# A change to a kernel

A Trainium2 kernel in Tile. Each change is traced through the code before it is run; then its result is given, and at the end why.

## The inputs

From the reference program:

~~~python
D_MODEL = 1024
BATCH = 1
SEQ = 256
DEPTH = 2
HEAD_DIM = 64
ROPE_THETA = 10000.0
NORM_EPS = 1e-6
N_BRANCH = 4
BRANCH_W = 4 * HEAD_DIM
A_HEADS = 4
A_BLOCK = 256
A_TOPK = 3
B_HEADS = 4
B_CMP_LEN = 32
B_CMP_STRIDE = 16
B_CMP_HIDDEN = 256
B_SLC_LEN = 64
B_SLC_TOPN = 16
B_WINDOW = 512
C_HEADS = 4
D_HEADS = 4
D_PATTERNS = ((128, 1), (512, 4), (2048, 16))
GATHER_QBLOCK = 32
DENSE_QBLOCK = 128
IN_SIZES = (
    BRANCH_W, BRANCH_W, BRANCH_W, BRANCH_W,
    BRANCH_W, 6 * HEAD_DIM, BRANCH_W, 3 * B_HEADS,
    3 * BRANCH_W, BRANCH_W,
    3 * len(D_PATTERNS) * D_HEADS * HEAD_DIM, BRANCH_W,
    N_BRANCH * D_MODEL,
)
IN_WIDTH = sum(IN_SIZES)
kernel_name = 'hybrid_moba_nsa_stickbreak_dilated'
_drawn_inputs = setup_inputs
def setup_inputs(seed: int = 0) -> dict:
    key = jax.random.key(seed)
    ks = jax.random.split(key, 9)
    f32 = jnp.float32
    x = jax.random.normal(ks[0], (BATCH, SEQ, D_MODEL), f32)
    norm_w = 1.0 + 0.02 * jax.random.normal(ks[1], (DEPTH, D_MODEL), f32)
    w_in = jax.random.normal(ks[2], (DEPTH, D_MODEL, IN_WIDTH), f32) * D_MODEL ** -0.5
    nsa_cmp_pos = 0.02 * jax.random.normal(ks[3], (DEPTH, 2, B_CMP_LEN, HEAD_DIM), f32)
    nsa_cmp_w1 = jax.random.normal(ks[4], (DEPTH, 2, B_CMP_LEN * HEAD_DIM, B_CMP_HIDDEN), f32) * (B_CMP_LEN * HEAD_DIM) ** -0.5
    nsa_cmp_w2 = jax.random.normal(ks[5], (DEPTH, 2, B_CMP_HIDDEN, HEAD_DIM), f32) * B_CMP_HIDDEN ** -0.5
    w_up = jax.random.normal(ks[6], (DEPTH, N_BRANCH, BRANCH_W, D_MODEL), f32) * BRANCH_W ** -0.5
    w_out = jax.random.normal(ks[7], (DEPTH, D_MODEL, D_MODEL), f32) * D_MODEL ** -0.5
    final_norm_w = 1.0 + 0.02 * jax.random.normal(ks[8], (D_MODEL,), f32)
    return {'x': x, 'norm_w': norm_w, 'w_in': w_in, 'nsa_cmp_pos': nsa_cmp_pos,
            'nsa_cmp_w1': nsa_cmp_w1, 'nsa_cmp_w2': nsa_cmp_w2, 'w_up': w_up,
            'w_out': w_out, 'final_norm_w': final_norm_w}
def setup_inputs(seed=0):
    import zlib
    import numpy as np
    out = dict(_drawn_inputs(seed))
    spreads = {}
    factors = {'norm_w': 4.807, 'nsa_cmp_pos': 8.0, 'final_norm_w': 2.994}
    for name, (base, spread) in spreads.items():
        noise = np.random.default_rng([zlib.crc32(name.encode()), seed]).standard_normal(out[name].shape)
        drawn = base * np.exp(spread * noise) if base else spread * noise
        out[name] = __import__('jax').numpy.asarray(drawn.astype(out[name].dtype))
    for name, factor in factors.items():
        out[name] = (out[name] * factor).astype(out[name].dtype)
    return out
~~~

## The kernel

This version passes the check below. Parts that the changes do not touch are left out, as marked.

~~~python
from contextlib import ExitStack
import concourse.bass as bass
import concourse.tile as tile
from concourse import mybir
from concourse._compat import with_exitstack
F32 = mybir.dt.float32
F32R = mybir.dt.float32r
AF = mybir.ActivationFunctionType
ALU = mybir.AluOpType
S = 256
D = 1024
L = 2
HD = 64
KT = D // 128
NEG = -1e30
RAW_BUFS = 4
W_BUFS = 6
WMAX = 1072
N_QKV = 16
N_P1 = 6
# ... lines 21 to 35 stand in the diff
            it.append(("U", (i, c), 1))
    it += [("N", "o0", 2), ("N", "o1", 2), ("N2", ("o2", "o3"), 4)]
    return it
def chunk_cols():
    c = {"bq": COL["qb"], "aq": COL["qa"], "ak": COL["ka"], "av": COL["va"], "ga": COL["ga"],
         "gb": COL["gb"], "gc": COL["gc"], "gd": COL["gd"],
         "cq": COL["qc"], "ck": COL["kc"], "cv": COL["vc"]}
    for g in range(3):
# ... lines 44 to 53 stand in the diff
    vec = nc.vector
    act = nc.scalar.activation
    def sb(name, shape, dt=F32):
        return pool.tile(shape, dt, name=name)
    class Ring:
        def __init__(self, name, n, shape, dt=F32, p=pool):
            self.free = [p.tile(shape, dt, name=f"{name}{i}") for i in range(n)]
        def get(self):
            return self.free.pop(0)
        def put(self, t):
            self.free.append(t)
    iden = sb("iden", [128, 128])
    cosT = sb("cosT", [128, 2, 64])
    sinT = sb("sinT", [128, 2, 64])
    masks = sb("masks", [128, 5, 384])
    cmask = sb("cmask", [128, 2, 2, 16])
    pe = sb("pe", [128, L, 32])
    w2k = sb("w2k", [128, L, 2, 128])
    w2v = sb("w2v", [128, L, 2, 64])
    mhalf = sb("mhalf", [128, 1])
    zero = sb("zero", [128, 1])
    xt = sb("xt", [128, 2, D])
    hh = [sb(f"hh{i}", [128, KT, S], F32R) for i in range(2)]
    hl = [sb(f"hl{i}", [128, KT, S], F32R) for i in range(2)]
    wid = [sb(f"wid{i}", [128, 2, S]) for i in range(4)]
    widh = sb("widh", [128, 2, S], F32R)
    widl = sb("widl", [128, 2, S], F32R)
    ss = sb("ss", [128, 2, 5])
    rstd = sb("rstd", [128, 2])
    ms = sb("ms", [128, 2])
    hc = sb("hc", [64, 256])
    pc = sb("pc", [128, 2, 4, 32])
# ... lines 86 to 92 stand in the diff
    wh = Ring("wh", W_BUFS, [128, WMAX], F32R)
    wl = Ring("wl", W_BUFS, [128, WMAX], F32R)
    qkv = Ring("qkv", N_QKV, [128, 512])
# ... lines 96 to 102 stand in the diff
    psS = Ring("psS", 2, [128, 512], F32, psum)
    psT = Ring("psT", 2, [128, 512], F32, psum)
    psO = psum.tile([128, 2, S], F32, name="psO")
    done = set()
    def rot(ring):
        t = ring.get()
        ring.put(t)
        return t
    items = []
    for l in range(L):
        for kind, name, n in layer_items():
            items.append((l, kind, name, n))
    halves = []
    half_src = {}
    n_reg = 0
    for l, kind, name, n in items:
        for j in range(n):
            if kind == "K":
                src, size = w_kvb[l, j], WMAX
            elif kind == "U":
                src, size = w_up[l, name[0], name[1]], 512
            else:
# ... lines 125 to 189 stand in the diff
        vec.tensor_reduce(out=ms[:, tt:tt + 1], in_=ss[:, tt, :], op=ALU.add, axis=mybir.AxisListType.X)
        nc.gpsimd.tensor_tensor(out=rstd[:, tt:tt + 1], in0=ms[:, tt:tt + 1], in1=mhalf, op=ALU.pow)
    def norm_scaled(tt, j, nw):
        t = qkv.get()
        vec.scalar_tensor_tensor(out=t, in0=xt[:, tt, 512 * j:512 * j + 512], scalar=rstd[:, tt:tt + 1],
                                 in1=nw[:, 512 * j:512 * j + 512], op0=ALU.mult, op1=ALU.mult)
        return t
    def norm_T(tt, j, t, l):
        b = rot(psT)
        for k in range(4):
            nc.tensor.transpose(b[:, 128 * k:128 * k + 128], t[:, 128 * k:128 * k + 128], iden)
        qkv.put(t)
        bv = b.rearrange("p (k t) -> p k t", k=4)
        o = slice(4 * j, 4 * j + 4), slice(128 * tt, 128 * tt + 128)
        nc.scalar.copy(hh[0][:, o[0], o[1]], bv)
        vec.tensor_tensor(out=hl[0][:, o[0], o[1]], in0=bv, in1=hh[0][:, o[0], o[1]].bitcast(F32),
                          op=ALU.subtract)
    def norm_a(tt, nw):
        norm_rstd(tt)
        return [norm_scaled(tt, j, nw) for j in range(2)]
    def norm_b(tt, ts, l):
        for j in range(2):
# ... lines 212 to 218 stand in the diff
            hi = his[h0 + k // 4][:, (k % 4) * w:(k % 4 + 1) * w]
            lo = los[h0 + k // 4][:, (k % 4) * w:(k % 4 + 1) * w]
            a, b = lhi[:, k, 128 * tt:128 * tt + 128], llo[:, k, 128 * tt:128 * tt + 128]
# ... lines 222 to 233 stand in the diff
        T = len(tts)
        t0 = tts[0]
        vec.tensor_tensor(out=t1[:, :n].rearrange("p (t h d) -> p t h d", t=T, h=nh),
                          in0=src.rearrange("p (t h d) -> p t h d", t=T, h=nh),
                          in1=cosT[:, t0:t0 + T, :].unsqueeze(2).to_broadcast([128, T, nh, 64]), op=ALU.mult)
        for i, tt in enumerate(tts):
            m = nh * 64
            vec.tensor_tensor(
                out=t2[:, i * m:(i + 1) * m].rearrange("p (h u d) -> p h u d", h=nh, u=2),
                in0=src[:, i * m:(i + 1) * m].rearrange("p (h u d) -> p h u d", h=nh, u=2)[:, :, ::-1, :],
# ... lines 244 to 249 stand in the diff
            for tt in range(2):
                nc.tensor.transpose(b[:, 256 * p + 128 * tt:256 * p + 128 * tt + 128],
                                    t[:, 256 * tt + 128 * p:256 * tt + 128 * p + 128], iden)
        copy_to(eng, dst, b)
    T_ = {}
    def post_rope(l, name, bank):
        t1, t2 = ropes(bank, 4, (0, 1))
        r = None
        if name == "bq":
            r = qkv.get()
            nc.scalar.copy(r, bank)
# ... lines 261 to 278 stand in the diff
        nc.scalar.copy(q, bank)
# ... lines 280 to 285 stand in the diff
        t = rope.get()
        act(out=t, in_=bank, func=AF.Tanh, scale=0.5)
        vec.scalar_tensor_tensor(out=wid[i].rearrange("p a b -> p (a b)"), in0=t, scalar=1.0, in1=bank,
                                 op0=ALU.add, op1=ALU.mult)
# ... lines 290 to 295 stand in the diff
        ts = []
        k = qkv.get()
        kt = qkv.get()
        kv = kt.rearrange("p (t s u d) -> p t s u d", t=2, s=2, u=2)
        for tt in range(2):
# ... lines 301 to 303 left out
            vec.tensor_tensor(
# ... lines 305 to 307 left out
                op=ALU.add)
            rope.put(t1)
# ... lines 310 to 316 stand in the diff
                nc.tensor.transpose(b[:, 256 * s + 128 * tt:256 * s + 128 * tt + 128],
                                    kt[:, 256 * tt + 128 * s:256 * tt + 128 * s + 128], iden)
        nc.scalar.copy(k, b)
# ... lines 320 to 326 stand in the diff
        bv = bank[:, 0:256].rearrange("p (b m u) -> p u m b", m=8, u=2)
        for br in range(2):
# ... lines 329 to 337 left out
        for br in range(2):
            xv = xk[:, 240 * br:240 * br + 240].rearrange("p (m b) -> p m b", b=15)
            c = 64 * br
            nc.scalar.copy(Xs[:, :, c:c + 15], xv)
            vec.tensor_tensor(out=Xs[:, :, c + 32:c + 47], in0=xv, in1=Xs[:, :, c:c + 15].bitcast(F32),
# ... lines 343 to 348 stand in the diff
        r, c = 32 * br, 64 * br
# ... lines 350 to 357 stand in the diff
        t_, u_ = t[0:64, 0:256], u[0:64, 0:256]
        nc.scalar.activation(out=t_, in_=hc, func=AF.Square)
        vec.tensor_scalar(out=t_, in0=t_, scalar1=0.044715, scalar2=1.0, op0=ALU.mult, op1=ALU.add)
        vec.tensor_tensor(out=t_, in0=t_, in1=hc, op=ALU.mult)
# ... lines 362 to 368 stand in the diff
        p1.put(u)
# ... lines 370 to 404 stand in the diff
        vec.reciprocal(out=m2[:, 0:8], in_=m1[:, 0:8])
        m2v = m2[:, 0:8].rearrange("p (a h) -> p a h", a=2)
        vec.tensor_tensor(out=m2v, in0=m2v, in1=sg[:, :, 0:4], op=ALU.mult)
        vec.tensor_tensor(out=pc[:, :, :, 0:16], in0=tv, in1=m2v.unsqueeze(3).to_broadcast([128, 2, 4, 16]), op=ALU.mult)
# ... lines 409 to 421 stand in the diff
        mm(b[:, 128:384], q[r:r + 64, qo + 128:qo + 256], k[r:r + 64, ko:ko + 256], start=True, stop=True)
        return b
    def score(b, p, g, mk, acc, first):
        for i, (c0, c1) in enumerate(((0, 128), (128, 384))):
# ... lines 426 to 430 left out
        pv = p[:, 0:384 * G].rearrange("p (g c) -> p g c", g=G)
        o = 2 * (G - 1)
        for i, (c0, c1) in enumerate(((0, 128), (128, 384))):
            act(out=pv[:, :, c0:c1], in_=pv[:, :, c0:c1], func=AF.Exp, bias=acc[:, o + i:o + i + 1], scale=-1.0,
                accum_out=acc[:, 8 + i:9 + i])
        vec.reciprocal(out=acc[:, 10:12], in_=den)
        if gate is not None:
            vec.tensor_tensor(out=acc[:, 10:12], in0=acc[:, 10:12], in1=gate, op=ALU.mult)
        for i, (c0, c1) in enumerate(((0, 128), (128, 384))):
# ... lines 440 to 453 left out
    def close_branch(l, i, scale):
        vec.scalar_tensor_tensor(out=wid[i].rearrange("p a b -> p (a b)"), in0=psO.rearrange("p a b -> p (a b)"),
                                 scalar=scale, in1=wid[i].rearrange("p a b -> p (a b)"), op0=ALU.mult, op1=ALU.mult)
        done.add((l, "wid", i))
    def vslice(v, tt, o):
# ... lines 459 to 477 stand in the diff
        b = mm_S(q, k, o, o, r)
# ... lines 479 to 489 stand in the diff
        if h == 3:
            qkv.put(q), qkv.put(k), qkv.put(v)
        yield from finish_head(l, 0, h, 1.0, NEXT[0])
    def head_b(l, h):
        q, k, v = T_[l, "bq"], T_[l, "bk"], T_[l, "bv"]
        r, o = 64 * (h % 2), 256 * (h // 2)
        ps, accs = [], []
        for s in range(2):
            b = mm_S(q, k, o, 256 * s, r)
            p, acc = p1.get(), small.get()
            score(b, p, 0, 0, acc, True)
# ... lines 501 to 516 stand in the diff
        for s in range(2):
            mm_PV(h, v[:, 64 * s:64 * s + 64], v[:, 128 + 64 * s:128 + 64 * s + 64], pts[s], False, s == 1)
            ptr.put(pts[s])
        if h == 3:
            qkv.put(q), qkv.put(k), qkv.put(v)
        yield from finish_head(l, 1, h, 1.0, NEXT[1])
    def head_c(l, h):
        q, k, v = T_[l, "cq"], T_[l, "ck"], T_[l, "cv"]
        r, o = 64 * (h % 2), 256 * (h // 2)
        b = mm_S(q, k, o, o, r)
        t, m, c = p1.get(), p1.get(), p1.get()
        vec.tensor_tensor(out=t[:, 0:384], in0=b[:, 0:384], in1=masks[:, 4, :], op=ALU.add)
        act(out=t[:, 0:384], in_=t[:, 0:384], func=AF.Tanh, scale=0.0625)
        vec.tensor_scalar(out=m[:, 0:384], in0=t[:, 0:384], scalar1=-0.5, scalar2=0.5, op0=ALU.mult, op1=ALU.add)
        nc.gpsimd.memset(c[:, 128:129], 1.0)
        nc.gpsimd.memset(c[:, 386:387], 1.0)
        for d0, n, c0 in ((0, 128, 0), (128, 256, 130)):
            vec.tensor_tensor_scan(out=c[:, c0:c0 + n][:, ::-1], data0=m[:, d0:d0 + n][:, ::-1],
                                   data1=zero.to_broadcast([128, n]), initial=1.0, op0=ALU.mult, op1=ALU.add)
        for d0, n, c0 in ((0, 128, 0), (128, 256, 130)):
# ... lines 537 to 546 stand in the diff
        if h == 3:
            qkv.put(q), qkv.put(k), qkv.put(v)
        yield from finish_head(l, 2, h, 0.5, NEXT[2])
    def head_d(l, h):
        r, o = 64 * (h % 2), 256 * (h // 2)
        p, acc = pd.get(), small.get()
        for g in range(3):
# ... lines 554 to 568 stand in the diff
            mm_PV(h, vslice(v, 0, 64 * h), vslice(v, 1, 64 * h), pts[g], g == 0, g == 2)
            ptr.put(pts[g])
        if h == 3:
            for g in range(3):
# ... lines 573 to 579 stand in the diff
    yacc = {}
    def post_merge(l, i, c, bank):
        t = tm.get()
# ... lines 583 to 591 stand in the diff
        for m in range(2):
            o = bank[:, 256 * m:256 * m + 256]
            for k in range(2):
                a, b = hi[:, k, 128 * m:128 * m + 128], lo[:, k, 128 * m:128 * m + 128]
# ... lines 596 to 607 stand in the diff
            y = yacc[c]
            vec.scalar_tensor_tensor(out=tf, in0=tf, scalar=1.0, in1=bank, op0=ALU.add, op1=ALU.mult)
# ... lines 610 to 616 left out
    def post_out(l, c, tt, bank):
        xs = xt[:, tt, 256 * c:256 * c + 256]
# ... lines 619 to 649 stand in the diff
                for j in range(2):
                    bank = pp.get()
# ... lines 652 to 683 left out
        elif kind == "W1":
# ... lines 685 to 688 left out
            def work():
                Xs = hh[1].rearrange("p a b -> p (a b)").rearrange("p (m c) -> p m c", c=128)
                for k in range(4):
# ... lines 692 to 697 stand in the diff
            bank = pp.get()
# ... lines 699 to 701 left out
        elif kind == "U":
            i, c = name
# ... lines 704 to 709 stand in the diff
        post_out(l, c, tt, bank)
        if c == 3:
# ... lines 712 to 787 stand in the diff
def _pack(inputs):
    import numpy as np
    w_in = np.asarray(inputs["w_in"])
    w1 = np.asarray(inputs["nsa_cmp_w1"])
# ... lines 792 to 803 left out
        for kind, name, n in layer_items():
# ... lines 805 to 831 left out
    pos = np.arange(S, dtype=f)
# ... lines 833 to 848 left out
    w2k = np.concatenate([w2[0], w2[0]], axis=-1)
    nw = np.concatenate([np.asarray(inputs["norm_w"]), np.asarray(inputs["final_norm_w"])[None]], axis=0)
# ... lines 851 to 857 left out
def kernel(**inputs):
# ... lines 859 to 866 left out
    for name in _INS:
        a = _np.ascontiguousarray(packed[name])
        arrays[f"{name}_dram"] = a
        args.append(nc.dram_tensor(f"{name}_dram", a.shape, _mybir.dt.from_np(a.dtype), kind="ExternalInput").ap())
    args.append(nc.dram_tensor("out_0_dram", (S, D), _mybir.dt.float32, kind="ExternalOutput").ap())
# ... lines 872 to 875 left out
~~~

## The check

Each version is built for the chip and then run in the instruction-level simulator with its race detector on. The run must end, and the outputs must be finite and agree with the reference within bounds. A version can fail by a data race, a semaphore race, a deadlock, NaN or inf, wrong values, a read of memory that it has not written, or a refusal by the build. The simulator fills memory that was never written with NaN and refuses most reads of bytes that still belong to an earlier tile. Tile gives a tile its slot at its first write; tiles of one tag take their slots in the order in which the code first writes them, while other ready work may be reordered; a deadlock over slots is found when the kernel is built.

## Change 1, to the kernel above

~~~diff
--- before.py
+++ after.py
@@ -21,15 +21,17 @@
 COL = dict(qa=0, ka=256, va=512, ga=768, qb=1024, kvb=1280, gb=1664, nsa=1920,
            qc=1932, kc=2188, vc=2444, gc=2700, qd=2956, kd=3724, vd=4492, gd=5260, merge=5516)
 def layer_items():
+    w1 = [("W1", (b, j), 1) for b in range(2) for j in range(4)]
+    ds = [("N", f"d{n}{g}", 2) for g in range(3) for n in "qkv"]
+    ts = [("T", "cq", 2), ("T", "ck", 2), ("N", "cv", 2), ("T", "gb", 2), ("T", "gc", 2), ("T", "gd", 2)]
     it = [("N2", ("bq", "aq"), 4), ("N", "ak", 2), ("N", "av", 2), ("T", "ga", 2), ("K", "bkv", 2),
           ("T1", "kcvc", 1)]
-    w1 = [("W1", (b, j), 1) for b in range(2) for j in range(4)]
-    ds = [("N", f"d{n}{g}", 2) for g in range(3) for n in "qkv"]
     for j in range(9):
-        it.append(ds[j])
+        if j < 6:
+            it.append(ts[j])
         if j < 8:
             it.append(w1[j])
-    it += [("T", "gb", 2), ("T", "cq", 2), ("T", "ck", 2), ("N", "cv", 2), ("T", "gc", 2), ("T", "gd", 2)]
+        it.append(ds[j])
     for i in range(4):
         for c in range(4):
             it.append(("M", (i, c), 2))
@@ -44,10 +46,124 @@
         for n in "qkv":
             c[f"d{n}{g}"] = COL[n + "d"] + 256 * g
     return c
+class Clock:
+    def __init__(self):
+        self.t = dict(pe=0.0, act=0.0, dve=0.0, pool=0.0, dma=0.0)
+        self.wr, self.rd = {}, {}
+    @staticmethod
+    def span(ap):
+        shape = ap.tensor.shape
+        row = 1
+        for n in shape[1:]:
+            row *= n
+        dims = ap.ap
+        p0 = ap.offset // row
+        lo = hi = ap.offset % row
+        for st, n in dims[1:]:
+            if st >= 0:
+                hi += st * (n - 1)
+            else:
+                lo += st * (n - 1)
+        return ap.tensor.name, (p0, p0 + dims[0][1], lo, hi + 1)
+    @staticmethod
+    def latest(book, key, sp):
+        m = 0.0
+        for (a, b, c, d), t in book.get(key, {}).items():
+            if t > m and a < sp[1] and sp[0] < b and c < sp[3] and sp[2] < d:
+                m = t
+        return m
+    def ready(self, *aps):
+        return max(self.latest(self.wr, *self.span(a)) for a in aps) + LAT
+    def idle(self, *aps):
+        r = 0.0
+        for a in aps:
+            s = self.span(a)
+            r = max(r, self.latest(self.wr, *s), self.latest(self.rd, *s))
+        return r + LAT
+    def note(self, eng, outs, ins, dur):
+        start = self.t[eng]
+        si = [self.span(a) for a in ins]
+        so = [self.span(a) for a in outs]
+        for s in si:
+            start = max(start, self.latest(self.wr, *s) + (0.0 if eng == "pe" else LAT))
+        if eng != "pe":
+            for s in so:
+                start = max(start, self.latest(self.wr, *s), self.latest(self.rd, *s) + LAT)
+        else:
+            for s in so:
+                start = max(start, self.latest(self.rd, *s) + LAT)
+        end = start + dur
+        if eng != "dma":
+            self.t[eng] = end
+        for book, spans in ((self.rd, si), (self.wr, so)):
+            for k, s in spans:
+                book.setdefault(k, {})[s] = end
+        return end
+LAT = 0.2
+WARM = 3
+END = object()
+MAXA = 4
+BACKLOG = 0.8
+LEAD = 2
+HORIZON = 0.3
+URGENT = 2.5
+def _is_ap(x):
+    return isinstance(x, bass.AP)
+class Engine:
+    OUT = ("out", "accum_out")
+    IN = ("in_", "in0", "in1", "data0", "data1", "lhsT", "rhs", "scalar", "scalar1", "scalar2", "bias", "scale",
+          "identity")
+    def __init__(self, eng, key, clk):
+        self.eng, self.key, self.clk = eng, key, clk
+    def __getattr__(self, op):
+        f = getattr(self.eng, op)
+        def call(*a, **k):
+            outs = [a[0]] if a else []
+            ins = [x for x in a[1:] if _is_ap(x)]
+            outs += [k[n] for n in self.OUT if _is_ap(k.get(n))]
+            ins += [k[n] for n in self.IN if _is_ap(k.get(n))]
+            self.clk.note(self.key, outs, ins, self.cost(op, outs, ins, k))
+            return f(*a, **k)
+        return call
+    def cost(self, op, outs, ins, k):
+        n = 1
+        for d in outs[0].shape[1:]:
+            n *= d
+        if self.key == "pe":
+            if op == "transpose":
+                return 0.11
+            m = 1
+            for d in ins[1].shape[1:]:
+                m *= d
+            if ins[1].dtype == F32R:
+                return max(m, 256) * 0.000426
+            return max(0.21, m * 0.00169)
+        if self.key == "act":
+            p = sum(_is_ap(k.get(x)) for x in ("bias", "scale", "accum_out"))
+            return 0.00083 * n + 0.1 + 0.09 * p
+        if self.key == "dve":
+            if op == "tensor_reduce":
+                n = ins[0].shape[1] * (ins[0].shape[2] if len(ins[0].shape) > 2 else 1)
+            if op == "reciprocal":
+                return 0.006 * n + 0.07
+            return (0.00052 if op in ("tensor_scalar", "memset") else 0.00104) * n + 0.065
+        if self.key == "pool":
+            return 0.5 if op == "tensor_tensor" else 0.001 * n + 0.04
+        return 0.0
+class Timed:
+    def __init__(self, nc, clk):
+        self.tensor = Engine(nc.tensor, "pe", clk)
+        self.vector = Engine(nc.vector, "dve", clk)
+        self.scalar = Engine(nc.scalar, "act", clk)
+        self.gpsimd = Engine(nc.gpsimd, "pool", clk)
 @with_exitstack
 def kernel_body(ctx: ExitStack, tc: tile.TileContext, x_in, w_half, w_kvb, w_up, norm_w, pe_in,
                       w2k_in, w2v_in, rope_in, mask_in, cmask_in, iden_in, out):
-    nc = tc.nc
+    dma = tc.nc.sync.dma_start
+    dma2 = tc.nc.sync.dma_start
+    clk = Clock()
+    nc = Timed(tc.nc, clk)
+    clk.t["pe"] = clk.t["dma"] = 0.0
     pool = ctx.enter_context(tc.tile_pool(name="sb", bufs=1))
     psum = ctx.enter_context(tc.tile_pool(name="ps", bufs=1, space=bass.MemoryType.PSUM))
     mm = nc.tensor.matmul
@@ -86,7 +202,8 @@
     sg = sb("sg", [128, 2, 12])
     gtk = sb("gtk", [128, 2, 16])
     gtv = sb("gtv", [128, 2, 4, 32])
-    kct = sb("kct", [128, 16])
+    kct = sb("kct", [128, 2, 16])
+    junk = sb("junk", [128, 1])
     vct = sb("vct", [128, 64])
     pct = sb("pct", [128, S])
     raw = Ring("raw", RAW_BUFS, [128, WMAX])
@@ -96,7 +213,7 @@
     rope = Ring("rope", 3, [128, 512])
     p1 = Ring("p1", N_P1, [128, 388])
     pd = Ring("pd", 2, [128, 3 * 384])
-    ptr = Ring("ptr", 4, [128, 384])
+    ptr = Ring("ptr", 6, [128, 384])
     tm = Ring("tm", 2, [128, 2, S])
     small = Ring("small", 10, [128, 16])
     pp = Ring("pp", 3, [128, 512], F32, psum)
@@ -125,65 +242,121 @@
                 src, size = w_half[n_reg], 1024
                 n_reg += 1
             halves.append((src, size))
-    state = dict(load=0, split=0, freed=0)
+    pos = []
+    p_ = 0.0
+    for l, kind, name, n in items:
+        d = {"U": 1.3, "W1": 0.9}.get(kind, 2.6)
+        for j in range(n):
+            pos.append(p_)
+            if not (kind in ("N", "N2", "K") and j % 2 == 0):
+                p_ += d if kind not in ("N", "N2", "K") else 2 * d
+    state = dict(at=0, pos=0.0, load=0, hi=0, lo=0)
     raws = {}
     his = {}
     los = {}
-    def emit_loads():
-        while state["load"] < len(halves) and raw.free:
+    def emit_loads(upto=1 << 30):
+        while state["load"] < min(len(halves), upto) and raw.free:
             h = state["load"]
             src, size = halves[h]
             t = raw.get()
-            nc.sync.dma_start(out=t[:, :size], in_=src)
+            dma(out=t[:, :size], in_=src)
+            clk.t["dma"] = max(clk.t["dma"], clk.idle(t) + 0.5) + size * 0.00143
+            clk.wr.setdefault(t.name, {})[(0, 128, 0, WMAX)] = clk.t["dma"] + 1.8
             raws[h] = t
             state["load"] += 1
-    def emit_split():
-        h = state["split"]
-        src, size = halves[h]
+    def emit_hi():
+        h = state["hi"]
+        size = halves[h][1]
+        his[h], los[h] = wh.get(), wl.get()
+        nc.scalar.copy(his[h][:, :size], raws[h][:, :size])
+        state["hi"] += 1
+    def emit_lo():
+        h = state["lo"]
+        size = halves[h][1]
         t = raws.pop(h)
-        a, b = wh.get(), wl.get()
-        nc.scalar.copy(a[:, :size], t[:, :size])
-        vec.tensor_tensor(out=b[:, :size], in0=t[:, :size], in1=a[:, :size].bitcast(F32), op=ALU.subtract)
+        vec.tensor_tensor(out=los[h][:, :size], in0=t[:, :size], in1=his[h][:, :size].bitcast(F32), op=ALU.subtract)
         raw.put(t)
-        his[h], los[h] = a, b
-        state["split"] += 1
+        state["lo"] += 1
         emit_loads()
+    def need_splits(n):
+        while state["lo"] < n:
+            if state["hi"] == state["lo"]:
+                emit_hi()
+            emit_lo()
+    def run_splits(horizon):
+        go = True
+        while go:
+            go = False
+            t = clk.t["pe"]
+            h = state["hi"]
+            if wh.free and h in raws:
+                u = t + pos[h] - state["pos"] - URGENT
+                if u < clk.t["act"] or max(clk.t["act"], clk.ready(raws[h])) < t + horizon:
+                    emit_hi()
+                    go = True
+            h = state["lo"]
+            if h < state["hi"]:
+                u = t + pos[h] - state["pos"] - URGENT
+                if clk.t["dve"] < t + horizon or u < clk.t["dve"]:
+                    emit_lo()
+                    go = True
     def release(h):
         wh.put(his.pop(h))
         wl.put(los.pop(h))
     posts = []
     attn_q = []
     attn = []
-    MAXA = 2
-    def step_fillers():
-        for g in list(posts):
-            if next(g, "end") == "end":
-                posts.remove(g)
-        for g in list(attn):
-            if next(g, "end") == "end":
-                attn.remove(g)
-        while len(attn) < MAXA and attn_q and attn_q[0][0] <= done:
-            g = attn_q.pop(0)[1]
-            attn.append(g)
-            if next(g, "end") == "end":
-                attn.remove(g)
-            break
+    def advance(c):
+        r = next(c[0], END)
+        c[1] = r
+        return r is not END
+    def due(c):
+        t = c[1]() if c[1] else 0.0
+        return None if t is None else t
+    def fill(slack, limit):
+        n = 0
+        for lst in (posts, attn):
+            for c in list(lst):
+                while n < limit:
+                    t = due(c)
+                    if t is None or t > clk.t["pe"] + slack:
+                        break
+                    n += 1
+                    if not advance(c):
+                        lst.remove(c)
+                        break
+        if n < limit and len(attn) < MAXA and attn_q and attn_q[0][0] <= done:
+            lead = state["lo"] - state["at"]
+            t0 = max(clk.idle(psS.free[0]), attn_q[0][2]())
+            if (max(clk.t["act"], clk.t["dve"]) < clk.t["pe"] + BACKLOG and lead >= LEAD and pd.free and len(p1.free) >= 3 and t0 < clk.t["pe"] + slack):
+                c = [attn_q.pop(0)[1], None]
+                n += 1
+                if advance(c):
+                    attn.append(c)
+        return n
+    def force():
+        if not fill(1e9, 1) and attn_q and attn_q[0][0] <= done and len(attn) < MAXA:
+            c = [attn_q.pop(0)[1], None]
+            if advance(c):
+                attn.append(c)
     def drain(need):
         n = 0
         while not need <= done:
-            step_fillers()
+            force()
             n += 1
             assert n < 10000, (need - done, [a[0] - done for a in attn_q[:1]], len(attn), len(posts))
-    def wait(k):
-        for _ in range(k):
-            yield
     def copy_to(eng, out_, in_):
-        if eng == "a":
+        if clk.t["act"] <= clk.t["dve"]:
             nc.scalar.copy(out_, in_)
         else:
             vec.tensor_copy(out_, in_)
-    def square(tt, c0, c1, col):
-        j = rot(p1)
+    def square(tt, c0, c1, col, eng="a"):
+        j = rot(rope)
+        if eng == "v":
+            xs = xt[:, tt, c0:c1]
+            vec.scalar_tensor_tensor(out=j[:, :c1 - c0], in0=xs, scalar=1.0 / 1024.0, in1=xs, op0=ALU.mult,
+                                     op1=ALU.mult, accum_out=ss[:, tt, col:col + 1])
+            return
         act(out=j[:, :c1 - c0], in_=xt[:, tt, c0:c1], func=AF.Square, scale=1.0 / 32.0,
             accum_out=ss[:, tt, col:col + 1])
     def norm_rstd(tt):
@@ -212,7 +385,7 @@
             norm_T(tt, j, ts[j], l)
     def load_nw(l):
         t = pd.get()
-        nc.sync.dma_start(out=t[:, :D], in_=norm_w[l:l + 1, :].broadcast_to([128, D]))
+        dma2(out=t[:, :D], in_=norm_w[l:l + 1, :].broadcast_to([128, D]))
         return t
     def mm_N(o, tt, h0, w, lhi, llo):
         for k in range(KT):
@@ -222,12 +395,16 @@
             mm(o, a, hi, start=(k == 0), stop=False)
             mm(o, a, lo, start=False, stop=False)
             mm(o, b, hi, start=False, stop=(k == KT - 1))
+            if k % 2:
+                yield
     def mm_T(o, h):
         for k in range(KT):
             hi, lo = his[h][:, 128 * k:128 * k + 128], los[h][:, 128 * k:128 * k + 128]
             mm(o, hi, hh[0][:, k, :], start=(k == 0), stop=False)
             mm(o, hi, hl[0][:, k, :], start=False, stop=False)
             mm(o, lo, hh[0][:, k, :], start=False, stop=(k == KT - 1))
+            if k % 2:
+                yield
     def ropes(src, nh, tts):
         n = len(tts) * nh * 64
         t1, t2 = rope.get(), rope.get()
@@ -244,6 +421,19 @@
                 in1=sinT[:, tt, :].rearrange("p (u d) -> p u d", u=2).unsqueeze(1).to_broadcast([128, nh, 2, 32]),
                 op=ALU.mult)
         return t1, t2
+    def bank_free(ring):
+        return clk.idle(ring.free[0])
+    def when(*aps, ring=None):
+        return lambda: max(clk.ready(*aps), bank_free(ring) if ring else 0.0)
+    seq = {}
+    def my_turn(key, n, *aps):
+        def f():
+            if seq["order"][seq["next"]] != key or len(ptr.free) < n:
+                return None
+            return max(clk.ready(*aps), bank_free(psT))
+        return f
+    def cond(key):
+        return lambda: 0.0 if key in done else None
     def transposes4(dst, t, eng):
         b = rot(psT)
         for p in range(2):
@@ -261,18 +451,19 @@
         vec.tensor_tensor(out=t1, in0=t1, in1=t2, op=ALU.add)
         rope.put(t2)
         pp.put(bank)
-        yield from wait(3)
+        yield when(t1, ring=psT)
         q = qkv.get()
         transposes4(q, t1, "a")
         T_[l, name] = q
         rope.put(t1)
         if r is not None:
-            yield
+            yield when(r, ring=psT)
             q = qkv.get()
             transposes4(q, r, "a")
             qkv.put(r)
             T_[l, "bqr"] = q
         done.add((l, name))
+        return
         yield
     def post_copy(l, name, bank):
         q = qkv.get()
@@ -280,6 +471,7 @@
         pp.put(bank)
         T_[l, name] = q
         done.add((l, name))
+        return
         yield
     def post_gate(l, name, bank):
         i = "abcd".index(name[1])
@@ -290,6 +482,7 @@
         rope.put(t)
         pp.put(bank)
         done.add((l, name))
+        return
         yield
     def post_bkv(l, banks):
         v = qkv.get()
@@ -310,7 +503,7 @@
             rope.put(t2)
             pp.put(banks[tt])
         vec.tensor_scalar(out=sg, in0=sg, scalar1=0.5, scalar2=0.5, op0=ALU.mult, op1=ALU.add)
-        yield from wait(3)
+        yield when(kt, ring=psT)
         b = rot(psT)
         for s in range(2):
             for tt in range(2):
@@ -320,7 +513,6 @@
         qkv.put(kt)
         T_[l, "bk"], T_[l, "bv"] = k, v
         done.add((l, "bkv"))
-        yield
     def post_kcvc(l, bank):
         Xs = hh[1].rearrange("p a b -> p (a b)").rearrange("p (m c) -> p m c", c=128)
         xk = rope.get()
@@ -343,6 +535,7 @@
                               op=ALU.subtract)
         rope.put(xk)
         done.add((l, "kcvc"))
+        return
         yield
     def post_hidden(l, br, bank):
         t = rot(p1)
@@ -350,8 +543,8 @@
         nc.scalar.copy(t[r:r + 15, 0:256], bank[c + 32:c + 47, 0:256])
         vec.tensor_tensor(out=hc[r:r + 15, :], in0=bank[c:c + 15, 0:256], in1=t[r:r + 15, 0:256], op=ALU.add)
         pp.put(bank)
-        yield
         if br == 1:
+            yield lambda: clk.ready(hc)
             yield from cmp_branch(l)
     def cmp_branch(l):
         t, u = p1.get(), p1.get()
@@ -362,7 +555,7 @@
         act(out=t_, in_=t_, func=AF.Tanh, scale=0.7978845608028654)
         vec.scalar_tensor_tensor(out=u_, in0=t_, scalar=1.0, in1=hc, op0=ALU.add, op1=ALU.mult)
         p1.put(t)
-        yield from wait(2)
+        yield when(u, ring=psT)
         b = rot(psT)
         for k in range(2):
             nc.tensor.transpose(b[:, 64 * k:64 * k + 64], u[0:64, 128 * k:128 * k + 128], iden[0:64, 0:64])
@@ -370,35 +563,36 @@
         bv = b[:, 0:128].rearrange("p (k c) -> p k c", k=2)
         act(out=gtk, in_=bv[:, :, 0:16], func=AF.Copy, scale=0.5)
         act(out=gtv, in_=bv[:, :, 32:64].unsqueeze(2).to_broadcast([128, 2, 4, 32]), func=AF.Copy, scale=0.5)
-        yield from wait(1)
+        yield when(gtk, gtv, ring=psT)
         b = rot(psT)
         for k in range(2):
             mm(b[:, 0:16], w2k[:, l, k, :], gtk[:, k, :], start=(k == 0), stop=(k == 1))
         for k in range(2):
             mm(b[:, 64:128], gtv[:, k].rearrange("p a b -> p (a b)"), w2v[:, l, k, :], start=(k == 0), stop=(k == 1))
-        nc.scalar.copy(kct, b[:, 0:16])
+        nc.scalar.copy(kct[0:64, 0, :], b[0:64, 0:16])
+        vec.tensor_copy(kct[64:128, 1, :], b[64:128, 0:16])
         nc.scalar.copy(vct, b[:, 64:128])
-        yield from wait(1)
+        while (l, "bq") not in done:
+            yield cond((l, "bq"))
+        yield when(kct, vct, T_[l, "bqr"], ring=psS)
         q = T_[l, "bqr"]
-        bs = [rot(psS), rot(psS)]
-        for e in range(2):
-            r = 64 * e
-            for tt in range(2):
-                for p in range(2):
-                    mm(bs[e][:, 32 * tt + 16 * p:32 * tt + 16 * p + 16],
-                       q[r:r + 64, 256 * p + 128 * tt:256 * p + 128 * tt + 128], kct[r:r + 64, :], start=True, stop=True)
+        b = rot(psS)
+        for tt in range(2):
+            for p in range(2):
+                mm(b[:, 64 * tt + 32 * p:64 * tt + 32 * p + 32], q[:, 256 * p + 128 * tt:256 * p + 128 * tt + 128],
+                   kct.rearrange("p a n -> p (a n)"), start=True, stop=True)
         t = p1.get()
         tv = t[:, 0:128].rearrange("p (a h n) -> p a h n", a=2, h=4)
         t8 = t[:, 0:128].rearrange("p (g n) -> p g n", n=16)
         m1, m2 = small.get(), small.get()
-        for e in range(2):
-            vec.tensor_tensor(out=tv[:, :, e::2, :], in0=bs[e][:, 0:64].rearrange("p (a h n) -> p a h n", a=2, h=2),
-                              in1=cmask[:, 0].unsqueeze(2).to_broadcast([128, 2, 2, 16]), op=ALU.add)
+        vec.tensor_tensor(out=tv, in0=b[:, 0:128].rearrange("p (a h n) -> p a h n", a=2, h=4),
+                          in1=cmask[:, 0].unsqueeze(2).to_broadcast([128, 2, 4, 16]), op=ALU.add)
         vec.tensor_reduce(out=m1[:, 0:8], in_=t8, op=ALU.max, axis=mybir.AxisListType.X)
         vec.tensor_tensor(out=t8, in0=t8, in1=m1[:, 0:8].unsqueeze(2).to_broadcast([128, 8, 16]), op=ALU.subtract)
         act(out=t[:, 0:128], in_=t[:, 0:128], func=AF.Exp, scale=0.125)
         qkv.put(q)
-        yield
+        while (l, "bkv") not in done:
+            yield cond((l, "bkv"))
         vec.tensor_tensor(out=tv, in0=tv, in1=cmask[:, 1].unsqueeze(2).to_broadcast([128, 2, 4, 16]), op=ALU.mult)
         vec.tensor_reduce(out=m1[:, 0:8], in_=t8, op=ALU.add, axis=mybir.AxisListType.X)
         vec.tensor_scalar(out=m1[:, 0:8], in0=m1[:, 0:8], scalar1=1e-30, scalar2=None, op0=ALU.max)
@@ -409,13 +603,12 @@
         p1.put(t)
         small.put(m1)
         small.put(m2)
-        yield from wait(1)
+        yield when(pc, ring=psT)
         b = rot(psT)
         for tt in range(2):
             nc.tensor.transpose(b[:, 128 * tt:128 * tt + 128], pc[:, tt].rearrange("p h n -> p (h n)"), iden)
         nc.scalar.copy(pct, b[:, 0:256])
         done.add((l, "cmp"))
-        yield
     def mm_S(q, k, qo, ko, r):
         b = rot(psS)
         mm(b[:, 0:128], q[r:r + 64, qo:qo + 128], k[r:r + 64, ko:ko + 128], start=True, stop=True)
@@ -459,19 +652,19 @@
         return v[:, 256 * tt + o:256 * tt + o + 64]
     def turn(l, i, h):
         while (l, "pv", i, h) not in done:
-            yield
+            yield cond((l, "pv", i, h))
     def finish_head(l, i, h, scale, last):
         done.add((l, "pv", i, h + 1))
         if h == 3:
+            done.add((l, "pvs", i))
             gn = (l, "g" + "abcd"[i])
             while gn not in done:
-                yield
-            yield
+                yield cond(gn)
+            yield when(psO)
             close_branch(l, i, scale)
             if last is not None:
                 done.add((l, "pv", last, 0))
-        yield
-    NEXT = {0: 1, 1: 3, 3: 2, 2: None}
+    NEXT = {0: 1, 1: 2, 2: 3, 3: None}
     def head_a(l, h):
         q, k, v = T_[l, "aq"], T_[l, "ak"], T_[l, "av"]
         r, o = 64 * (h % 2), 256 * (h // 2)
@@ -479,11 +672,12 @@
         p, acc = p1.get(), small.get()
         score(b, p, 0, 0, acc, True)
         softmax(p, 1, acc)
-        yield from wait(2)
+        yield my_turn((l, 0, h), 1, p)
         pt = transpose_P(p, 0)
+        seq["next"] += 1
         p1.put(p)
         small.put(acc)
-        yield from wait(1)
+        yield when(pt)
         yield from turn(l, 0, h)
         mm_PV(h, vslice(v, 0, 64 * h), vslice(v, 1, 64 * h), pt, True, True)
         ptr.put(pt)
@@ -501,16 +695,18 @@
             softmax(p, 1, acc, gate=sg[:, :, 4 * (s + 1) + h])
             ps.append(p)
             accs.append(acc)
-            yield
-        yield
+            if s == 0:
+                yield lambda: bank_free(psS)
         pts = []
         for s in range(2):
+            yield my_turn((l, 1, h), 2 - s, ps[s])
             pts.append(transpose_P(ps[s], 0))
             p1.put(ps[s])
             small.put(accs[s])
-            yield
+        seq["next"] += 1
+        yield when(*pts)
         while (l, "cmp") not in done:
-            yield
+            yield cond((l, "cmp"))
         yield from turn(l, 1, h)
         mm(psO[r:r + 64, h // 2, :], vct[32 * h:32 * h + 32, :], pct[32 * h:32 * h + 32, :], start=True, stop=False,
            tile_position=(32 * h, r))
@@ -537,10 +733,11 @@
             vec.scalar_tensor_tensor(out=t[:, d0:d0 + n], in0=t[:, d0:d0 + n], scalar=1.0, in1=c[:, c0 + 1:c0 + 1 + n],
                                      op0=ALU.add, op1=ALU.mult)
         p1.put(m), p1.put(c)
-        yield from wait(2)
+        yield my_turn((l, 2, h), 1, t)
         pt = transpose_P(t, 0)
+        seq["next"] += 1
         p1.put(t)
-        yield from wait(1)
+        yield when(pt)
         yield from turn(l, 2, h)
         mm_PV(h, vslice(v, 0, 64 * h), vslice(v, 1, 64 * h), pt, True, True)
         ptr.put(pt)
@@ -554,15 +751,16 @@
             b = mm_S(T_[l, f"dq{g}"], T_[l, f"dk{g}"], o, o, r)
             score(b, p, g, 1 + g, acc, g == 0)
             if g < 2:
-                yield
+                yield lambda: bank_free(psS)
         softmax(p, 3, acc)
-        yield from wait(2)
         pts = []
         for g in range(3):
+            yield my_turn((l, 3, h), 3 - g, p)
             pts.append(transpose_P(p, 384 * g))
-            yield
+        seq["next"] += 1
         pd.put(p)
         small.put(acc)
+        yield when(*pts)
         yield from turn(l, 3, h)
         for g in range(3):
             v = T_[l, f"dv{g}"]
@@ -573,7 +771,9 @@
                 for n in "qkv":
                     qkv.put(T_[l, f"d{n}{g}"])
         yield from finish_head(l, 3, h, 1.0, NEXT[3])
-    def split_wid(i):
+    wsplit = [None]
+    def split_wid(l, i):
+        wsplit[0] = (l, i)
         nc.scalar.copy(widh, wid[i])
         vec.tensor_tensor(out=widl, in0=wid[i], in1=widh.bitcast(F32), op=ALU.subtract)
     Tm = {}
@@ -583,9 +783,9 @@
         act(out=t.rearrange("p a b -> p (a b)"), in_=bank, func=AF.Tanh, scale=0.5)
         pp.put(bank)
         Tm[l, i, c] = t
-        if c == 0:
+        if c == 0 and wsplit[0] != (l, i):
             drain({(l, "wid", i)})
-            split_wid(i)
+            split_wid(l, i)
     def mm_U(bank, h):
         hi = his[h][:, 0:512].rearrange("p (k c) -> p k c", k=2)
         lo = los[h][:, 0:512].rearrange("p (k c) -> p k c", k=2)
@@ -596,12 +796,15 @@
                 mm(o, a, widh[:, k, :], start=(k == 0), stop=False)
                 mm(o, a, widl[:, k, :], start=False, stop=False)
                 mm(o, b, widh[:, k, :], start=False, stop=(k == 1))
+            yield
     def post_U(l, i, c, bank):
         t = Tm.pop((l, i, c))
         tf = t.rearrange("p a b -> p (a b)")
         yl = hl[1][:, 2 * c:2 * c + 2, :].rearrange("p a b -> p (a b)")
         yh = hh[1][:, 2 * c:2 * c + 2, :].rearrange("p a b -> p (a b)")
         if i == 0:
+            while not qkv.free:
+                force()
             y = yacc[c] = qkv.get()
             vec.scalar_tensor_tensor(out=y, in0=tf, scalar=1.0, in1=bank, op0=ALU.add, op1=ALU.mult)
         else:
@@ -619,31 +822,44 @@
         vec.scalar_tensor_tensor(out=xs, in0=bank[:, 0:256], scalar=0.25, in1=xs, op0=ALU.mult, op1=ALU.add)
         pp.put(bank)
         square(tt, 256 * c, 256 * c + 256, c)
-    def final(tt, nw):
+        if l == L - 1:
+            if c == 0:
+                fin[tt] = [qkv.get(), qkv.get()]
+            vec.tensor_tensor(out=fin[tt][c // 2][:, 256 * (c % 2):256 * (c % 2) + 256], in0=xs,
+                              in1=nws[L][:, 256 * c:256 * c + 256], op=ALU.mult)
+    fin = {}
+    def final(tt):
         norm_rstd(tt)
         for j in range(2):
-            t = norm_scaled(tt, j, nw)
-            nc.sync.dma_start(out=out[128 * tt:128 * tt + 128, 512 * j:512 * j + 512], in_=t)
-            qkv.put(t)
+            t = fin[tt][j]
+            if j:
+                act(out=t, in_=t, func=AF.Copy, scale=rstd[:, tt:tt + 1])
+            else:
+                vec.tensor_scalar(out=t, in0=t, scalar1=rstd[:, tt:tt + 1], scalar2=None, op0=ALU.mult)
+            dma(out=out[128 * tt:128 * tt + 128, 512 * j:512 * j + 512], in_=t)
     def queue_attention(l):
         done.add((l, "pv", 0, 0))
+        seq["order"] = [(l, i, h) for i in (0, 1, 2, 3) for h in range(4)] + [None]
+        seq["next"] = 0
         n = lambda *a: {(l, x) for x in a}
         for h in range(4):
-            attn_q.append((n("aq", "ak", "av"), head_a(l, h)))
+            attn_q.append((n("aq", "ak", "av"), head_a(l, h), lambda: clk.ready(T_[l, "aq"], T_[l, "ak"])))
         for h in range(4):
-            attn_q.append((n("bq", "bkv"), head_b(l, h)))
+            attn_q.append((n("bq", "bkv"), head_b(l, h), lambda: clk.ready(T_[l, "bq"], T_[l, "bk"])))
         for h in range(4):
-            attn_q.append((n(*[f"d{a}{g}" for a in "qkv" for g in range(3)]), head_d(l, h)))
+            attn_q.append((n("cq", "ck", "cv"), head_c(l, h), lambda: clk.ready(T_[l, "cq"], T_[l, "ck"])))
         for h in range(4):
-            attn_q.append((n("cq", "ck", "cv"), head_c(l, h)))
+            attn_q.append((n(*[f"d{a}{g}" for a in "qkv" for g in range(3)]), head_d(l, h),
+                           lambda: clk.ready(T_[l, "dq0"], T_[l, "dk0"])))
     POST = {"aq": post_rope, "ak": post_rope, "bq": post_rope, "av": post_copy, "cq": post_copy, "ck": post_copy,
             "cv": post_copy, "ga": post_gate, "gb": post_gate, "gc": post_gate, "gd": post_gate}
     for g in range(3):
         POST[f"dq{g}"] = POST[f"dk{g}"] = post_rope
         POST[f"dv{g}"] = post_copy
     def add_post(g):
-        if next(g, "end") != "end":
-            posts.append(g)
+        c = [g, None]
+        if advance(c):
+            posts.append(c)
     def slots_of(l, kind, name, h0):
         if kind == "N2" and name[0] == "o2":
             for tt in range(2):
@@ -692,6 +908,7 @@
                     m = 4 * j + k
                     mm(bank[:, 0:256], Xs[:, m, :], his[h0][:, 256 * k:256 * k + 256], start=(m == 0), stop=False)
                     mm(bank[:, 0:256], Xs[:, m, :], los[h0][:, 256 * k:256 * k + 256], start=False, stop=(m == 15))
+                yield
             yield (work, (lambda: add_post(post_hidden(l, br, bank))) if j == 3 else None, [h0])
         elif kind == "M":
             i, c = name
@@ -704,6 +921,7 @@
             bank = pp.get()
             yield (lambda: mm_U(bank, h0), lambda: post_U(l, i, c, bank), [h0])
     hid = [None]
+    wfree = [None]
     nws = {}
     pend = {}
     def out_done(l, c, tt, bank):
@@ -712,76 +930,109 @@
             if l + 1 < L:
                 pend[tt] = norm_a(tt, nws[l + 1])
             else:
-                final(tt, nws[l + 1])
-                if tt == 1:
-                    pd.put(nws[l + 1])
+                final(tt)
     def first_done(l, j):
         pass
     with tc.manual_schedule():
-        nc.sync.dma_start(out=xt[:, 0, :], in_=x_in[0:128, :])
-        nws[0] = load_nw(0)
-        nc.sync.dma_start(out=xt[:, 1, :], in_=x_in[128:256, :])
-        nc.gpsimd.dma_start(out=iden, in_=iden_in)
-        nc.gpsimd.dma_start(out=cosT, in_=rope_in[:, 0])
-        nc.gpsimd.dma_start(out=sinT, in_=rope_in[:, 1])
-        nc.gpsimd.dma_start(out=masks, in_=mask_in)
-        nc.gpsimd.dma_start(out=cmask, in_=cmask_in)
-        nc.gpsimd.dma_start(out=pe, in_=pe_in)
-        nc.gpsimd.dma_start(out=w2k, in_=w2k_in)
-        nc.gpsimd.dma_start(out=w2v, in_=w2v_in)
+        vec.memset(ss, 0.0)
+        vec.memset(ss[:, :, 4:5], 1e-6)
         vec.memset(mhalf, -0.5)
         vec.memset(zero, 0.0)
-        vec.memset(ss, 0.0)
-        vec.memset(ss[:, :, 4:5], 1e-6)
+        act(out=junk, in_=zero, func=AF.Square)
+        warm = rope.get()
+        vec.memset(warm, 0.0)
+        for j in range(2):
+            dma(out=xt[:, 0, 512 * j:512 * j + 512], in_=x_in[0:128, 512 * j:512 * j + 512])
+        dma2(out=iden, in_=iden_in)
+        nws[0] = load_nw(0)
+        emit_loads(2)
+        dma(out=xt[:, 1, :], in_=x_in[128:256, :])
+        emit_loads()
+        dma2(out=cosT, in_=rope_in[:, 0])
+        dma2(out=sinT, in_=rope_in[:, 1])
+        for _ in range(WARM):
+            mm(psS.free[0], warm[:, 0:128], warm, start=True, stop=True)
+        rope.put(warm)
+        clk.t["pe"] = clk.t["act"] = clk.t["dve"] = clk.t["pool"] = 3.1
+        clk.t["dma"] = 5.0
+        for tt in range(2):
+            square(tt, 0, 512, 0)
+            square(tt, 512, 1024, 1, "v")
+            pend[tt] = norm_a(tt, nws[0])
+            if tt == 0:
+                emit_hi()
+                norm_T(0, 0, pend[0][0], 0)
+                emit_lo()
+                norm_T(0, 1, pend[0][1], 0)
+                emit_hi()
+                emit_lo()
         nc.gpsimd.memset(hc, 0.0)
         nc.gpsimd.memset(pc, 0.0)
-        emit_loads()
-        for tt in range(2):
-            square(tt, 0, 384, 0)
-            square(tt, 384, 768, 1)
-            square(tt, 768, 1024, 2)
-            pend[tt] = norm_a(tt, nws[0])
-            if tt == 0:
-                norm_b(0, pend[0], 0)
-                emit_split(), emit_split()
-        slot_no = 0
-        slot_of_free = []
+        nc.gpsimd.memset(kct, 0.0)
         h0 = 0
         for n, (l, kind, name, nh) in enumerate(items):
             if kind == "N2" and name[0] == "bq":
                 queue_attention(l)
+                wfree[0] = (l, 0)
                 pd.put(nws.pop(l)) if l else None
                 nc.gpsimd.memset(hh[1].bitcast(F32), 0.0)
             gen = slots_of(l, kind, name, h0)
             for si, (work, after, freed) in enumerate(gen):
-                boundary = kind == "N2"
                 if kind == "N2" and name[0] == "bq" and si == 1 and 1 in pend:
                     norm_b(1, pend.pop(1), l)
                     if l == 0:
                         pd.put(nws.pop(0))
                 if kind == "N2" and name[0] == "o2" and si == 3 and l + 1 < L:
                     norm_b(0, pend.pop(0), l + 1)
-                step_fillers()
-                need = h0 + nh
-                if kind == "T" or kind == "M":
-                    need = h0 + si + 1
+                if kind in ("T", "M"):
+                    lo_, hi_ = h0 + si, h0 + si + 1
                 elif kind == "N2":
-                    need = min(h0 + nh, h0 + 2 * (si % 2 + 1)) if si < 2 else h0 + nh
-                while state["split"] < need:
-                    emit_split()
+                    lo_, hi_ = h0 + 2 * (si % 2), h0 + 2 * (si % 2) + 2
+                else:
+                    lo_, hi_ = h0, h0 + nh
+                state["at"] = lo_
+                first = pos[lo_] + (2.6 if kind in ("N", "K") and si else 0.0)
                 if kind == "W1":
                     drain({(l, "kcvc")})
-                work()
-                cap = 2 if nh == 1 else 1
-                while cap and state["split"] < len(halves) and wh.free and state["split"] in raws:
-                    emit_split()
-                    cap -= 1
+                if kind == "U":
+                    ins = [widl]
+                elif kind == "W1":
+                    ins = [hh[1]]
+                elif kind in ("T", "M", "T1"):
+                    ins = [hl[0]]
+                else:
+                    tt = si // 2 if kind == "N2" else si
+                    ins = [hl[1 if name[0][0] == "o" else 0][:, :, 128 * tt:128 * tt + 128]]
+                run_splits(HORIZON)
+                g = None
+                while True:
+                    state["pos"] = first
+                    run_splits(HORIZON)
+                    fill(0.0, 2)
+                    run_splits(HORIZON)
+                    if g is None:
+                        need_splits(hi_)
+                        ins += [los[h] for h in range(lo_, hi_)]
+                        while max(clk.ready(*ins), 0.0) > clk.t["pe"] + 0.1 and fill(0.3, 1):
+                            run_splits(HORIZON)
+                        g = work()
+                    if next(g, END) is END:
+                        break
+                    first += 0.65
                 if after:
                     after()
                 for h in freed:
                     release(h)
-                if kind == "M" and name == (3, 0) and si == 0:
-                    nws[l + 1] = None
+                if kind == "U" and name[1] == 3:
+                    wfree[0] = (l, name[0] + 1)
+                if wfree[0] != wsplit[0] and (l, "wid", wfree[0][1]) in done and wfree[0][0] == l:
+                    split_wid(*wfree[0])
+            if n == 0:
+                dma2(out=masks, in_=mask_in)
+                dma2(out=cmask, in_=cmask_in)
+                dma2(out=pe, in_=pe_in)
+                dma2(out=w2k, in_=w2k_in)
+                dma2(out=w2v, in_=w2v_in)
             if kind == "M" and name == (3, 1):
                 nws[l + 1] = load_nw(l + 1)
             h0 += nh
~~~

### Trace

1. The diff, hunk by hunk.
- `layer_items`: `ts[j]`, `w1[j]`, `ds[j]` interleaved; C inputs precede D.
- `Clock`, `Engine`, `Timed`: a build-time cost model wrapped round four engines; all DMAs go to `tc.nc.sync`.
- `kct` becomes `[128, 2, 16]`; new `junk`; `ptr` 4 to 6.
- `emit_hi`/`emit_lo` replace `emit_split`; `fill` and `force` replace `step_fillers`; `MAXA` 2 to 4.
- `copy_to` picks its engine by clock; `square` takes its scratch from `rot(rope)` and gains a VectorE form.
- `mm_N`, `mm_T`, `mm_U` and the W1 `work` become generators.
- Post functions and heads: fixed waits become `when`, `cond`, `my_turn`.
- `cmp_branch`: two half writes of `kct`, one `psS` bank, 128-row contraction.
- `NEXT` and `attn_q` order become 0, 1, 2, 3.
- `split_wid` tracked by `wsplit`/`wfree`; `post_U` forces until `qkv.free`.
- `post_out`/`final`: `fin` tiles, norm weight applied before `rstd`.
- Prologue: warm-up matmuls, `memset(kct)`, late loads of `masks`, `cmask`, `pe`, `w2k`, `w2v`.

2. Ordering. The diff writes no semaphore, and every ring tile is a persistent tile whose accesses Tile tracks. The removed `wait(k)` blocks only spaced the emission. The clock moves program order, so the hazards are a ring tile handed out while live, an empty ring, and the `drain` assert.

3. SBUF growth: `ptr` 2 × 384 × 4 = 3072 B, `kct` 64 B, `junk` 4 B before padding. The total cannot be formed, because the size of `vct`'s neighbours in lines left out and the padding are not all printed. PSUM stays at 3 + 2 + 2 + 1 = 8 banks.

4. Is `kct` complete before its read? `nc.gpsimd.memset(kct, 0.0)` covers all of it. Then `kct[0:64, 0, :]` and `kct[64:128, 1, :]` are written, so it is block diagonal. `w2k` is `concatenate([w2[0], w2[0]])`, so both halves of `b[:, 0:16]` hold the same keys. For `tt=0, p=0` the output is columns 0:32: head 0 in 0:16, head 1 in 16:32. For `tt=1, p=1` it is columns 96:128: heads 2 and 3. Column = 64·tt + 16·h + n, which is the `a h n` view with `h=4`. Each matmul has `start=True, stop=True`; per the Trainium skill, "PSUM — Partial Sum Buffer", such a start clears bits and leaves data, so earlier columns survive. The `vec.tensor_copy` reads PSUM from partition 64 and writes partition 64, one input, which is legal.

5. Late constant loads. They are emitted at `n == 0` after the item `("bq","aq")`. Head A needs `"ak"` and `"av"` (items 1, 2), so `masks` is loaded first. `pe` is read in the `kcvc` path, and `w2k`, `w2v`, `cmask` in `cmp_branch`, all later. `cosT`/`sinT` are loaded in the prologue, ahead of the first `ropes`. `iden` precedes `norm_T(0, 0, ...)`.

6. Prologue sums. `ss` is zeroed, column 4 is 1e-6. Column 0 gets Σ(x/32)² over 0:512; column 1 gets Σ(x/1024)·x over 512:1024. Both equal Σx²/1024, and columns 2, 3 stay 0, so the reduce over 5 columns gives mean plus eps. The Trainium skill does not say how the builder treats `accum_out` on `scalar_tensor_tensor`; the operands are SBUF fp32 from partition 0. `post_out` overwrites columns 0 to 3 later. `warm` is memset before the three fp32 matmuls into `psS.free[0]`, 512 columns, one bank; `zero` is set before the `junk` activation.

7. Does `rot(rope)` find a tile? In the prologue `warm` is put back first. In `post_out` all rope users finished before the `wid` drains. `post_rope` holds `t1` across a yield: with one held, the next `ropes` takes the other two. With two held the next would pop an empty list. `when(t1, ring=psT)` comes due once `clk.t["pe"]` passes four VectorE ops (about 1.9 in all), while an N slot advances the PE clock by 24 × 0.109 = 2.6 per token tile and calls `fill(0.0, 2)` five times. The `BACKLOG` gate limits VectorE queueing, so the pending post is advanced within the next item.

8. Weight halves. `run_splits` guards `emit_hi` with `wh.free and h in raws`. `need_splits(hi_)` is unguarded: can `wh` be empty? Halves are taken in order and released after their item, so at most 4 (an N2 item) of 6 are needed. `raws[h]` exists because each `emit_lo` puts its raw tile and calls `emit_loads`. `raw.put(t)` follows the last read of `t`.

9. `p1` (6 tiles) with four heads. Admission in `fill` needs `len(p1.free) >= 3`. Head B takes one, yields, takes a second. B0 and B1 admitted leave 4; B2 leaves 3; B3 leaves 2; three second gets would then underflow. But `fill` advances due heads before admitting, and B0's `bank_free(psS)` names the same bank as the admission's `clk.idle(psS.free[0])`. So B0 takes its second tile first: free 4, B1 admitted 3, second 2, B2 blocked. `cmp_branch` then still finds 2. Head C returns two of three before yielding. In `fill`, head D is gated by `pd.free`.

10. `ptr` and turn order. `my_turn` lets transposes run only in `seq["order"]`, the order in which `turn` grants PV. Head D needs 3 free at `g=0`, 2, then 1; no other head can take between. Earlier heads hold `ptr` and run PV first, so no cycle forms. B heads waiting for `"cmp"` hold at most 6; `cmp_branch` needs none. `finish_head` waits for `gb`, `gc`, `gd`, all before the M items.

11. `qkv` count (16). Worst moments: all D tiles are 9; A (3) is finished long before; B holds `bq`, `bk`, `bv`, C holds 3, `bqr` 1. The sum 9 + 3 + 3 + 1 = 16 fits even if B and C were still open, and `bqr` returns after `w1[7]`. In U(0, c) the loop `while not qkv.free: force()` closes the shortage. At the end 4 `yacc` plus 4 `fin` fit.

12. `widh`/`widl`. `wfree = (l, 0)` at layer start; the split is emitted only with `(l, "wid", 0) in done`, and the previous layer's U reads are earlier in program order. After U(i, 3), `wfree` becomes `(l, i+1)`, past the last reader. For i+1 = 4, `(l, "wid", 4)` is never in `done`. `post_merge` skips the split only when `wsplit[0] == (l, i)`. `psO`: the next branch's PV opens after `close_branch` through `done.add((l, "pv", last, 0))`.

13. Final norm. `nws[2]` is loaded at M (3, 1) of layer 1. Slot order per tile is c = 0, 1 (N items), then 2, 3, so `fin[tt]` is made at c = 0 and all four quarters are written before `final` at `c == 3`. x·nw·rstd equals the earlier product up to rounding. `load_nw` calls `pd.get()` after `drain` of `wid 3`, when D heads have returned both tiles.

14. Accumulation across yields. Work interleaved in `mm_N`/`mm_T` uses `psT`, `psS`, `psO`, never the open `pp` bank. Every `rot` bank is read before the next yield. The bodies at lines 652 to 683 are left out, so whether each `work` returns a generator rests on the printed lambdas, which do.

15. Weighing. No printed line gives a certain fault. The possible ones are build-time: an empty `rope` or `p1` ring, SBUF space, or refusal of the VectorE `accum_out`. The riskiest new access is the full 128-row read of `kct`, closed by `nc.gpsimd.memset(kct, 0.0)`. The forecast is a pass.

Verdict before the run: it passes the check (chance of passing: 64 in 100).

### Result

The version failed with a data race.

~~~text
PsumBankConflict: PSUM bank conflict (core 0): PE WRITE(psO_162) and the earlier PE WRITE(psO_162) both use PSUM bank 7, partitions 0-31, and nothing orders them: the earlier instruction is PE instruction #1246 and engine PE is only synchronized with PE instructions through #1245. PSUM collision: two Tensor Engine matmuls from different row tiles (stationary operands at SBUF partitions 0 and 64, tiling mode 32x64) write the same PSUM bank quadrant (partitions 0-63 and 0-63) without ordering. The PE array runs different row tiles of one tiling mode concurrently; on trn2 this is NRT error 1004 (PSUM_COLLISION) at 4 or more fp32 columns per matmul and silently wrong sums at 1-2 columns.
Prior Instruction I-1838 :  PE Matmult wait:S[Activation_49]>=155 out=[dt.float32@psO_162_set:[[512, 64], [1, 256]]] in=[dt.float32@pct_93_set:[[256, 32], [1, 256]], dt.float32@vct_92_set:[[64, 32], [1, 64]]] start_tensor_calc=True stop_tensor_calc=False tile_size=(32, 64) tile_position=(0, 0) 
Current Instruction I-1859 :  PE Matmult out=[dt.float32@psO_162_set+256:[[512, 64], [1, 256]]] in=[dt.float32@pct_93_set+16384:[[256, 32], [1, 256]], dt.float32@vct_92_set+4096:[[64, 32], [1, 64]]] start_tensor_calc=True stop_tensor_calc=False tile_size=(32, 64) tile_position=(64, 0) 
~~~

## Trying a fix

In `head_b`, the matmul from `vct[32 * h:32 * h + 32, :]` uses `tile_position=(32 * h, r)`. Head 0 is I-1838, PE #1246: position (0, 0), columns 0:256 of `psO`, partitions 0-63. Head 2 is I-1859: position (64, 0), columns 256:512, same partitions and bank 7. PE is synchronized only through #1245, and Tile adds no TensorE wait beyond queue order. Likely `MAXA = 4` with the new `fill` set it off: several B heads wait for `"cmp"`, then issue without an intervening dependent wait. Heads 1 and 3 repeat the slip at positions 32 and 96. A repair must remove the row tiles: spacing emission gives no ordering. A block-masked `vct` makes every head contract all 128 rows. Reusing `gtv`, dead after its matmuls, needs no SBUF.

~~~diff
--- before.py
+++ after.py
@@ -205,5 +205,5 @@
     kct = sb("kct", [128, 2, 16])
     junk = sb("junk", [128, 1])
-    vct = sb("vct", [128, 64])
+    vct = gtv.rearrange("p a b c -> p (a b c)").rearrange("p (h d) -> p h d", h=4)
     pct = sb("pct", [128, S])
     raw = Ring("raw", RAW_BUFS, [128, WMAX])
@@ -572,5 +572,7 @@
         nc.scalar.copy(kct[0:64, 0, :], b[0:64, 0:16])
         vec.tensor_copy(kct[64:128, 1, :], b[64:128, 0:16])
-        nc.scalar.copy(vct, b[:, 64:128])
+        nc.gpsimd.memset(gtv, 0.0)
+        for h in range(4):
+            nc.scalar.copy(vct[32 * h:32 * h + 32, h, :], b[32 * h:32 * h + 32, 64:128])
         while (l, "bq") not in done:
             yield cond((l, "bq"))
@@ -709,6 +711,5 @@
             yield cond((l, "cmp"))
         yield from turn(l, 1, h)
-        mm(psO[r:r + 64, h // 2, :], vct[32 * h:32 * h + 32, :], pct[32 * h:32 * h + 32, :], start=True, stop=False,
-           tile_position=(32 * h, r))
+        mm(psO[r:r + 64, h // 2, :], vct[:, h, :], pct, start=True, stop=False, tile_position=(0, r))
         for s in range(2):
             mm_PV(h, v[:, 64 * s:64 * s + 64], v[:, 128 + 64 * s:128 + 64 * s + 64], pts[s], False, s == 1)
~~~

All four heads now use row position 0 with 128 rows; zeros in `vct` remove the other heads' rows, and `pct` is written on all 128 partitions. `gtv` holds 256 values per partition, exactly four blocks of 64, so SBUF shrinks. Tile orders the reuse after the reading matmuls. The added copies move the build-time clock, so emission order may shift towards an empty ring, and the race may have hidden a later fault. A pass is likelier. Chance of passing: 80 in 100.

The patched version passed the check.

The pass confirms that removing the 32-row tiles cures the fault; the patched version was not run on a chip. Each head now contracts all 128 rows from row position 0, with zeros for the other heads' rows, so no order is added between heads. The try said that a repair must remove the row tiles, which is too strict: a wait that orders each pair of them would also meet the rule. It gives up row tiling of this matmul, and `cmp_branch` pays one `gtv` memset and three more copies per call. How the parked heads came to issue stays likely, not proven.

## Why change 1 failed

The rule is in the Trainium skill, "PSUM — Partial Sum Buffer": different row tiles of one tiling mode may not write one bank × quadrant at the same time, even at disjoint columns, and software has to order them.

The line also stands in the passing kernel. There `MAXA = 2` admitted head 2 only after head 0 ended, so its score and transpose waits likely ordered the pair.

That page measures error 1004 when such writes overlap; whether these two overlap on a chip, with other matmuls between them, is unsettled.

The trace in hindsight. Step 2 reduced the hazards to ring misuse and the `drain` assert, on the ground that Tile tracks the accesses. Tracking leaves two TensorE writes to one bank in queue order alone.

No step visited the `tile_position=(32 * h, r)` matmul, printed as diff context in `head_b`. Putting in h=0 and h=2 would have shown the pair.

Step 10 held the likely trigger: "B heads waiting for `"cmp"` hold at most 6". At two `ptr` tiles each that is three heads, 0 to 2, but it was tested only for deadlock. Step 9's "B2 blocked" is temporary: `p1.put(ps[s])` returns the tiles before the `"cmp"` wait. Step 12 checked `psO` between branches, not between heads.

Step 3's reason is wrong as well: the neighbours of `vct` are printed with their shapes. Step 15's "The possible ones are build-time" was false. Step 4's block-diagonal `kct` holds, and the same idea, applied to `vct`, made the repair.

To carry over. When a change lets more heads be open at once or reorders TensorE emission, list the matmuls, unchanged ones too, whose stationary operand covers only part of the 128 rows, with or without a `tile_position`. Work out bank and partitions per index, and find the wait that orders each pair of different row tiles of one tiling mode sharing a bank × quadrant.
